# A change to a kernel

A Trainium2 kernel in Tile. Each change is traced through the code before it is run; then its result is given, and at the end why.

## The inputs

From the reference program:

~~~python
D_MODEL = 1024
BATCH = 1
SEQ = 512
DEPTH = 1
MLA_HEADS = 8
MLA_Q_RANK = 384
MLA_KV_RANK = 256
MLA_NOPE_DIM = 64
MLA_ROPE_DIM = 32
MLA_V_DIM = 64
MLA_QK_DIM = MLA_NOPE_DIM + MLA_ROPE_DIM
FOX_HEADS = 8
FOX_HEAD_DIM = 64
FOX_WIDTH = FOX_HEADS * FOX_HEAD_DIM
MIX_WIDTH = MLA_HEADS * MLA_V_DIM + FOX_WIDTH
ROPE_THETA = 10000.0
BLOCK_Q = 128
IN_SPLITS = (MLA_Q_RANK, MLA_KV_RANK, MLA_ROPE_DIM, FOX_WIDTH, FOX_WIDTH, FOX_WIDTH, FOX_HEADS)
IN_WIDTH = sum(IN_SPLITS)
PEER_HEADS = 8
N_KEYS = 128
N_EXPERTS = N_KEYS * N_KEYS
PEER_QDIM = 256
PEER_HALF = PEER_QDIM // 2
PEER_TOPK = 16
PEER_CHUNK = 64
EPS = 1e-6
kernel_name = "hybrid_mla_fox_peer_adaln_layer"
_drawn_inputs = setup_inputs
def setup_inputs(seed: int = 0) -> dict:
    key = jax.random.key(seed)
    ks = jax.random.split(key, 24)
    f32 = jnp.float32
    D = D_MODEL
    def nrm(k, shape, scale):
        return jax.random.normal(k, shape, f32) * scale
    def gain(k, n):
        return 1.0 + 0.02 * jax.random.normal(k, (n,), f32)
    x = jax.random.normal(ks[0], (BATCH, SEQ, D), f32)
    c = jax.random.normal(ks[1], (BATCH, D), f32)
    offset = jax.random.randint(ks[2], (BATCH, 1), 0, 1024, dtype=jnp.int32)
    positions = (offset + jnp.arange(SEQ, dtype=jnp.int32)[None, :]).astype(jnp.int32)
    return {
        "x": x,
        "c": c,
        "positions": positions,
        "w_ada": nrm(ks[3], (D, 6 * D), 0.5 * D ** -0.5),
        "b_ada": nrm(ks[4], (6 * D,), 0.01),
        "norm1_g": gain(ks[5], D),
        "w_in": nrm(ks[6], (D, IN_WIDTH), D ** -0.5),
        "mla_qa_g": gain(ks[7], MLA_Q_RANK),
        "mla_kva_g": gain(ks[8], MLA_KV_RANK),
        "w_uq": nrm(ks[9], (MLA_Q_RANK, MLA_HEADS * MLA_QK_DIM), MLA_Q_RANK ** -0.5),
        "w_ukv": nrm(ks[10], (MLA_KV_RANK, MLA_HEADS * (MLA_NOPE_DIM + MLA_V_DIM)), MLA_KV_RANK ** -0.5),
        "mla_q_g": gain(ks[11], MLA_QK_DIM),
        "mla_k_g": gain(ks[12], MLA_QK_DIM),
        "fox_q_g": gain(ks[13], FOX_HEAD_DIM),
        "fox_k_g": gain(ks[14], FOX_HEAD_DIM),
        "b_f": 2.0 + 0.5 * jax.random.normal(ks[15], (FOX_HEADS,), f32),
        "w_o": nrm(ks[16], (MIX_WIDTH, D), MIX_WIDTH ** -0.5),
        "norm2_g": gain(ks[17], D),
        "w_pq": nrm(ks[18], (D, PEER_HEADS * PEER_QDIM), D ** -0.5),
        "sub_keys": nrm(ks[19], (PEER_HEADS, 2, N_KEYS, PEER_HALF), PEER_HALF ** -0.5),
        "peer_u": nrm(ks[20], (N_EXPERTS, D), D ** -0.5),
        "peer_v": nrm(ks[21], (N_EXPERTS, D), PEER_HEADS ** -0.5),
    }
def setup_inputs(seed=0):
    import zlib
    import numpy as np
    out = dict(_drawn_inputs(seed))
    spreads = {}
    factors = {'b_ada': 5.929,
     'norm1_g': 8.0,
     'mla_qa_g': 8.0,
     'mla_kva_g': 8.0,
     'mla_q_g': 8.0,
     'mla_k_g': 8.0,
     'fox_q_g': 8.0,
     'fox_k_g': 8.0,
     'b_f': 4.512,
     'norm2_g': 6.703}
    for name, (base, spread) in spreads.items():
        noise = np.random.default_rng([zlib.crc32(name.encode()), seed]).standard_normal(out[name].shape)
        drawn = base * np.exp(spread * noise) if base else spread * noise
        out[name] = __import__('jax').numpy.asarray(drawn.astype(out[name].dtype))
    for name, factor in factors.items():
        out[name] = (out[name] * factor).astype(out[name].dtype)
    return out
~~~

## The kernel

This version passes the check below. Parts that the changes do not touch are left out, as marked.

~~~python
import math
from contextlib import ExitStack
import numpy as np
import concourse.bass as bass
import concourse.bacc as bacc
import concourse.tile as tile
from concourse import mybir
from concourse.bass_utils import run_bass_kernel_spmd
F32 = mybir.dt.float32
F32R = mybir.dt.float32r
F16 = mybir.dt.float16
I32 = mybir.dt.int32
U16 = mybir.dt.uint16
AF = mybir.ActivationFunctionType
OP = mybir.AluOpType
AX = mybir.AxisListType
PSUM = bass.MemoryType.PSUM
P = 128
S = 512
D = 1024
KD = D // P
NT = S // P
H = 8
QR, KVR, ND, RD, VD = 384, 256, 64, 32, 64
QK = ND + RD
FD = 64
EPS = 1e-6
NK = 128
TOPK = 16
NE = NK * NK
PAIRS = [(a, b) for a in range(TOPK) for b in range(TOPK) if (a + 1) * (b + 1) <= TOPK]
NP = len(PAIRS)
BIG = 1e30
SPARSE = 3
DENSE = [0, 1, 2]
ND_T = len(DENSE) * P
GT = 16
NG = ND_T // GT
GI = 8
GSCALE = 4096.0
OT = 8
AHEAD = 10
def pair_runs():
    runs, col, a = [], 0, 0
    while a < TOPK:
        nb = TOPK // (a + 1)
        a2 = a
        while a2 < TOPK and TOPK // (a2 + 1) == nb:
            a2 += 1
        runs.append((col, a, a2 - a, nb))
        col += (a2 - a) * nb
        a = a2
    return runs
def pipe(tasks, lag=1):
    live, tasks, n = [], iter(tasks), 0
    while True:
        t = next(tasks, None)
        if t is not None:
            live.append((n, t))
        elif not live:
            return
        for s, g in reversed(live):
            if (n - s) % lag == 0 and next(g, live) is live:
                live = [x for x in live if x[1] is not g]
        n += 1
        yield
class Layer:
    def __init__(self, ctx, tc, I, out):
        self.tc, self.nc, self.I, self.out = tc, tc.nc, I, out
        pool = lambda name, bufs=1, **k: ctx.enter_context(tc.tile_pool(name=name, bufs=bufs, **k))
        self.cp = pool("cp")
        self.w8p = pool("w8", 6)
        self.k4p = pool("k4", 23)
        self.k3p = pool("k3", 6)
        self.k2p = pool("k2", 7)
        self.wk = pool("wk", 2)
        self.ps = pool("ps", 8, space=PSUM)
        self.dr = pool("dr", 1, space=bass.MemoryType.DRAM)
    def bank(self, shape=(P, 512), name="bank"):
        return self.ps.tile(list(shape), F32, name=name, tag="bank")
    def k4(self, shape, name, dt=F32):
        return self.k4p.tile(list(shape), dt, name=name, tag="k4")
    def k3(self, shape, name, dt=F32):
        return self.k3p.tile(list(shape), dt, name=name, tag="k3")
    def k2(self, shape, name, dt=F32):
        return self.k2p.tile(list(shape), dt, name=name, tag="k2")
    def w8(self, shape, name, dt=F32):
        return self.w8p.tile(list(shape), dt, name=name, tag="w")
    def sm(self, shape, name, dt=F32, bufs=None):
        return self.wk.tile(list(shape), dt, name=name, tag=name, **({"bufs": bufs} if bufs else {}))
    def rsqrt(self, out, ss, n, inv):
        g = self.nc.gpsimd
        t = self.sm([P, 16], "rst", bufs=4)[:, :n]
        g.tensor_scalar(t, ss, inv, EPS, op0=OP.mult, op1=OP.add)
        g.tensor_tensor(out=out, in0=t, in1=self.mhalf[:, :n], op=OP.pow)
    def transposes(self, srcs, evac, rows=P):
        for j0 in range(0, len(srcs), 4):
            n = min(4, len(srcs) - j0)
            pb = self.bank()
            for j in range(n):
                self.nc.tensor.transpose(pb[:rows, j * P:(j + 1) * P], srcs[j0 + j], self.ident)
            evac(j0, n, pb[:rows, :n * P].rearrange("p (n t) -> p n t", n=n))
    def ecopy(self, dst, src, i=0):
        if i % 2:
            self.nc.vector.tensor_copy(dst, src)
        else:
            self.nc.scalar.copy(dst, src)
    def into(self, dst, i=0):
        return lambda j, n, p: self.ecopy(dst[:, j:j + n, :], p, i + j // 4)
    def scaled(self, dst, a, b=None):
        def f(j, n, p):
            for q in range(n):
                d, s, x = dst[:, j + q, :], p[:, q, :], j + q
                if x % 2:
                    if b is None:
                        self.nc.vector.tensor_scalar(d, s, a[:, x:x + 1], None, op0=OP.mult)
                    else:
                        self.nc.vector.tensor_scalar(d, s, a[:, x:x + 1], b[:, x:x + 1], op0=OP.mult, op1=OP.add)
                else:
                    self.nc.scalar.activation(d, s, AF.Identity, scale=a[:, x:x + 1],
                                              bias=0.0 if b is None else b[:, x:x + 1])
        return f
    def mm(self, pb, lhs, rhs, kd):
        for k in range(kd):
            self.nc.tensor.matmul(pb, lhs(k), rhs(k), start=(k == 0), stop=(k == kd - 1))
    def setup(self):
        nc, cp, I = self.nc, self.cp, self.I
        v = nc.vector
        self.csb = cp.tile([P, KD], F32, name="csb")
        nc.sync.dma_start(self.csb, I["c"])
        self.cols = cp.tile([P, 6 * KD], F32, name="cols")
        nc.sync.dma_start(self.cols, I["cols"])
        nc.scalar.activation(self.csb, self.csb, AF.Silu)
        self.x = [None] * NT
        self.mods = {}
        self.mhalf = cp.tile([P, 16], F32, name="mhalf")
        v.memset(self.mhalf, -0.5)
        jp = self.k4([P, P], "jp")
        nc.gpsimd.iota(jp, pattern=[[1, P]], base=0, channel_multiplier=-1, allow_small_or_imprecise_dtypes=True)
        self.ident = cp.tile([P, P], F32, name="ident")
        v.tensor_scalar(self.ident, jp, 0.0, None, op0=OP.is_equal)
        self.tri = cp.tile([P, P], F32, name="tri")
        v.tensor_scalar(self.tri, jp, 0.0, None, op0=OP.is_ge)
        self.ones = cp.tile([P, P], F32, name="ones")
        v.memset(self.ones, 1.0)
        self.mask = cp.tile([P, S], F32, name="mask")
        v.memset(self.mask, 0.0)
        v.tensor_scalar(self.mask[:, S - P:], jp, 0.0, BIG, op0=OP.is_gt, op1=OP.mult)
        self.io = cp.tile([P, P], F32, name="io")
        nc.gpsimd.iota(self.io, pattern=[[1, P]], base=0, channel_multiplier=0, allow_small_or_imprecise_dtypes=True)
        self.io16 = cp.tile([P, NK, OT], F16, name="io16")
        v.tensor_copy(self.io16, self.io[:, :, None].to_broadcast([P, NK, OT]))
        self.qcol_a = cp.tile([QK, 1], F32, name="qcol_a")
        self.qcol_b = cp.tile([FD + 2, 1], F32, name="qcol_b")
        g = cp.tile([ND, 4], F32, name="gcols")
        nc.sync.dma_start(g, I["gcols"])
        v.memset(self.qcol_a, -QK ** -0.5)
        v.memset(self.qcol_b, 1.0)
        v.memset(self.qcol_b[FD:FD + 1], -1.0)
        v.scalar_tensor_tensor(out=self.qcol_a[:ND], in0=g[:, 0:1], scalar=-QK ** -0.5, in1=g[:, 1:2],
                               op0=OP.mult, op1=OP.mult)
        v.scalar_tensor_tensor(out=self.qcol_b[:FD], in0=g[:, 2:3], scalar=-FD ** -0.5, in1=g[:, 3:4],
                               op0=OP.mult, op1=OP.mult)
        self.latg = cp.tile([P, 5], F32, name="latg")
        nc.sync.dma_start(self.latg, I["lat_g"])
        self.bf = cp.tile([P, H], F32, name="bf")
        nc.sync.dma_start(self.bf, I["b_f"].to_broadcast([P, H]))
        self.logf = [cp.tile([P, H], F32, name=f"logf{i}") for i in range(NT)]
        self.rope_tables()
    def rope_tables(self):
        nc, cp, I = self.nc, self.cp, self.I
        v = nc.vector
        hf = RD // 2
        n = NT * hf
        pos = cp.tile([P, NT], I32, name="pos")
        nc.sync.dma_start(pos, I["pos"])
        frq = cp.tile([P, hf], F32, name="frq")
        nc.sync.dma_start(frq, I["inv_freq"].to_broadcast([P, hf]))
        rg = self.k3([P, 2 * RD], "rg")
        nc.sync.dma_start(rg, I["rope_g"].to_broadcast([P, 2 * RD]))
        posf = cp.tile([P, NT], F32, name="posf")
        v.tensor_copy(posf, pos)
        work = self.k3([P, 5, n], "ropework")
        r, kf, rc, sn, cs = (work[:, j] for j in range(5))
        for i in range(NT):
            v.tensor_scalar(r[:, i * hf:(i + 1) * hf], frq, posf[:, i:i + 1], None, op0=OP.mult)
        magic = 1.5 * 2.0 ** 23
        v.tensor_scalar(kf, r, 1.0 / (2.0 * math.pi), magic, op0=OP.mult, op1=OP.add)
        v.tensor_scalar(kf, kf, magic, None, op0=OP.subtract)
        left = 2.0 * math.pi
        for _ in range(3):
            m, e = math.frexp(left)
            part = math.floor(m * 256) / 256 * 2.0 ** e
            left -= part
            v.scalar_tensor_tensor(out=r, in0=kf, scalar=-part, in1=r, op0=OP.mult, op1=OP.add)
        v.scalar_tensor_tensor(out=r, in0=kf, scalar=-float(np.float32(left)), in1=r, op0=OP.mult, op1=OP.add)
        top = 3.1415925
        v.tensor_scalar(rc, r, math.pi / 2, -2.0 * math.pi, op0=OP.is_gt, op1=OP.mult)
        v.scalar_tensor_tensor(out=rc, in0=r, scalar=math.pi / 2, in1=rc, op0=OP.add, op1=OP.add)
        for src, dst in ((r, sn), (rc, cs)):
            v.tensor_scalar(src, src, -top, top, op0=OP.max, op1=OP.min)
            nc.scalar.activation(dst, src, AF.Sin)
        sn, cs = (t.rearrange("p (a b) -> p a b", a=NT) for t in (sn, cs))
        self.rope = {}
        for j, name in enumerate("qk"):
            g1 = rg[:, j * RD:j * RD + hf][:, None, :].to_broadcast([P, NT, hf])
            g2 = rg[:, j * RD + hf:(j + 1) * RD][:, None, :].to_broadcast([P, NT, hf])
            c = cp.tile([P, NT, RD], F32, name="rc_" + name)
            s = cp.tile([P, NT, RD], F32, name="rs_" + name)
            v.tensor_tensor(out=c[:, :, :hf], in0=cs, in1=g1, op=OP.mult)
            v.tensor_tensor(out=c[:, :, hf:], in0=cs, in1=g2, op=OP.mult)
            v.scalar_tensor_tensor(out=s[:, :, :hf], in0=sn, scalar=-1.0, in1=g2, op0=OP.mult, op1=OP.mult)
            v.tensor_tensor(out=s[:, :, hf:], in0=sn, in1=g1, op=OP.mult)
            self.rope[name] = (c, s)
    def load(self, out, in_):
        with self.tc.issue_after(self.last_load.ins):
            self.nc.sync.dma_start(out, in_)
    def wload(self, src):
        kd, n = src.shape[1:]
        step = min(4, 2048 // n)
        parts = []
        for k in range(0, kd, step):
            w = self.w8([P, min(step, kd - k), n], "w")
            self.last_load = self.nc.sync.dma_start(w, src[:, k:min(kd, k + step), :])
            parts.append(w)
        return lambda k: parts[k // step][:, k % step, :]
    def mod_sums(self, w, n=KD):
        v = self.nc.vector
        acc = self.k3([P, 512], "macc")
        v.tensor_scalar(acc, w(0), self.csb[:, 0:1], None, op0=OP.mult)
        for k in range(1, n):
            v.scalar_tensor_tensor(out=acc, in0=w(k), scalar=self.csb[:, k:k + 1], in1=acc, op0=OP.mult, op1=OP.add)
        return acc
    def mod_cols(self, j, name, bias, gain=None, n=KD):
        nc = self.nc
        t = self.mods[name] = self.mods.get(name) or self.cp.tile([P, KD], F32, name=name)
        for half in range(2):
            w = self.wload(self.I["w_ada"][j, half])
            acc = self.mod_sums(w, n)
            yield
            pb = self.bank()
            cs = slice(half * 4, half * 4 + 4)
            for q in range(4):
                qs = slice(q * P, (q + 1) * P)
                for k in range(n, KD):
                    nc.tensor.matmul(pb[:, q:q + 1], w(k)[:, qs], self.csb[:, k:k + 1], start=(k == n), stop=False)
                nc.tensor.matmul(pb[:, q:q + 1], acc[:, qs], self.ones[:, 0:1], start=(n == KD), stop=True)
            nc.vector.tensor_tensor(out=t[:, cs], in0=pb[:, :4], in1=self.cols[:, bias * KD:][:, cs], op=OP.add)
            if gain is not None:
                nc.vector.scalar_tensor_tensor(out=t[:, cs], in0=t[:, cs], scalar=1.0,
                                               in1=self.cols[:, gain * KD:][:, cs], op0=OP.add, op1=OP.mult)
    def mod_row(self, j, name, row):
        nc = self.nc
        t = self.k4([P, D], name)
        self.mods[name] = t
        for half in range(2):
            c = slice(half * 512, (half + 1) * 512)
            b = self.k3([P, 512], name + "b")
            acc = self.mod_sums(self.wload(self.I["w_ada"][j, half]))
            self.load(b, self.I["rows"][row:row + 1, c].to_broadcast([P, 512]))
            yield
            pb = self.bank()
            nc.tensor.matmul(pb, self.ones, acc, start=True, stop=True)
            nc.vector.tensor_tensor(out=t[:, c], in0=pb, in1=b, op=OP.add)
    def normed_T(self, dst, x, a, b):
        nc = self.nc
        h = self.k4([P, D], "xn")
        ss, rstd = self.sm([P, 1], "nss"), self.sm([P, 1], "nrs")
        nc.scalar.activation(h, x, AF.Square, accum_out=ss)
        self.rsqrt(rstd, ss, 1, 1.0 / D)
        nc.vector.tensor_scalar(h, x, rstd, None, op0=OP.mult)
        yield
        self.transposes([h[:, k * P:(k + 1) * P] for k in range(KD)], self.scaled(dst, a, b))
    def weights(self, name, src=None):
        if name not in self.wt:
            self.wt[name] = self.wload(self.I[name] if src is None else src)
        return self.wt[name]
    def hidden(self, i, T):
        T["hT"] = self.k4([P, KD, P], "hT")
        x = self.k4([P, D], "x")
        if i < 2:
            self.nc.sync.dma_start(x, self.I["x"][i * P:(i + 1) * P, :])
        else:
            self.load(x, self.I["x"][i * P:(i + 1) * P, :])
        yield from self.normed_T(T["hT"], x, self.mods["a1"], self.mods["b1"])
    def latent_q(self, i, T):
        nc, v = self.nc, self.nc.vector
        w = self.weights("w_c0")
        pq = self.bank()
        self.mm(pq[:, :QR], lambda k: T["hT"][:, k, :], lambda k: w(k), KD)
        T["cl"] = cl = self.k3([P, QR + KVR], "cl")
        T["ssl"] = ss = self.sm([P, 3], "ssl", bufs=NT)
        rs = self.sm([P, 1], "rslq")
        nc.scalar.activation(cl[:, :QR], pq[:, :QR], AF.Square, accum_out=ss[:, 0:1], scale=QR ** -0.5)
        self.rsqrt(rs, ss[:, 0:1], 1, 1.0)
        v.tensor_scalar(cl[:, :QR], pq[:, :QR], rs, None, op0=OP.mult)
        yield
    def latent_k(self, i, T):
        nc, v = self.nc, self.nc.vector
        n1 = KVR + RD + H
        w = self.weights("w_c1")
        pk = self.bank()
# ... lines 303 to 339 left out
    def mla_tile(self, i, T):
# ... lines 341 to 344 left out
        HQ = H // 2
# ... lines 346 to 368 left out
        hf = RD // 2
# ... lines 370 to 388 left out
        self.head_transposes(T["Qa"], qa, QK, self.qcol_a)
    def head_transposes(self, dst, src, rows, gain):
        def ev(j, n, p):
            if gain is None:
                self.nc.vector.tensor_copy(dst[:, j:j + n, :], p)
            else:
                self.nc.scalar.activation(dst[:, j:j + n, :], p, AF.Identity, scale=gain)
        self.transposes([src[:, h, :] for h in range(H)], ev, rows)
# ... lines 397 to 414 left out
    def fox_v(self, i, T):
        w = self.weights("w_fv")
        pb = self.bank()
        self.mm(pb, lambda k: T["hT"][:, k, :], lambda k: w(k), KD)
        self.nc.scalar.copy(T["V"][:, 1].rearrange("p h d -> p (h d)"), pb)
        yield
    def head(self, i, T, g, h):
        nc, v = self.nc, self.nc.vector
        n = (i + 1) * P
        Q, K = (("Qa", "Ka"), ("Qb", "Kb"))[g]
        A = T[i].setdefault("att", {})
# ... lines 426 to 462 left out
    def heads(self, i, T):
        return [self.head(i, T, g, h) for g in range(2) for h in range(H)]
    def out_proj(self, i, T, half):
        nc = self.nc
        if half == 0:
# ... lines 468 to 474 left out
        nc.vector.tensor_tensor(out=t, in0=pb, in1=self.mods["g1"][:, cs], op=OP.mult)
        nc.gpsimd.tensor_tensor(out=self.x[i][:, cs], in0=self.x[i][:, cs], in1=t, op=OP.add)
        if half == 1:
            nc.sync.dma_start(self.xd[i], self.x[i])
        yield
    def queries(self, group, T, c):
        nc = self.nc
        n = len(group) * P
        G = T[group[0]]
# ... lines 484 to 495 left out
        for a in range(len(group)):
            pb = self.bank()
            for j in range(4):
                nc.tensor.matmul(pb[:, j * NK:(j + 1) * NK], qT[:, j, a * P:(a + 1) * P], keys[:, j, :],
                                 start=True, stop=True)
            i = group[a]
            sc = T[i]["sc", c] = self.k2([P, 4, NK], "sc")
            nc.scalar.copy(sc.rearrange("p a b -> p (a b)"), pb)
    def best(self, i, T, c):
        if c == 0:
            T["tv"] = self.sm([P, H, 2, TOPK], "tv", bufs=2)
            T["ti"] = self.sm([P, H, 2, TOPK], "ti", U16, bufs=2)
        for j in range(4):
            s2 = self.sm([P, NK], "sc2", bufs=1)
            h, z = 2 * c + j // 2, j % 2
            self.top16(T["sc", c][:, j, :], s2, T["tv"][:, h, z], T["ti"][:, h, z])
    def choose(self, i, T):
        ids, gate = (self.cp.tile([P, H, TOPK], dt, name=x + str(i)) for x, dt in (("ids", I32), ("gate", F32)))
        for hh in range(2):
            hs = slice(4 * hh, 4 * hh + 4)
            yield from self.select(T["tv"][:, hs], T["ti"][:, hs], ids[:, hs], gate[:, hs])
        self.chosen[i] = tuple(t.rearrange("p h k -> p (h k)") for t in (ids, gate))
    def hidden2(self, i, group, T):
        nc = self.nc
# ... lines 520 to 522 left out
        hT, a = T[group[0]]["h2T"], group.index(i)
        yield from self.normed_T(full, self.x[i], self.mods["a2"], self.mods["b2"])
        for q in range(2):
            nc.gpsimd.tensor_copy(hT[q][:, :, a * P:(a + 1) * P], full[:, q * 4:(q + 1) * 4, :])
        if i == SPARSE:
            self.h2 = self.k4([P, KD, P], "h2")
            self.transposes([full[:, k, :] for k in range(KD)], self.into(self.h2))
        else:
            nc.sync.dma_start(self.hd[i], full)
    def dense_h2(self):
        nc = self.nc
        self.hhi, self.hlo = ([self.k4([P, 2, ND_T], x, F32R) for _ in range(4)] for x in ("hhi", "hlo"))
        for i in DENSE:
            h = self.k4([P, KD, P], "h2r")
            nc.sync.dma_start(h, self.hd[i])
            t = DENSE.index(i) * P
            for q in range(4):
                hi, lo, src = self.hhi[q][:, :, t:t + P], self.hlo[q][:, :, t:t + P], h[:, 2 * q:2 * q + 2]
                nc.scalar.copy(hi, src)
                nc.vector.tensor_tensor(out=lo, in0=src, in1=hi, op=OP.subtract)
    def top16(self, src, scratch, vals, idx):
        v = self.nc.vector
        v.max(out=vals[:, :8], in_=src)
        v.max_index(out=idx[:, :8], in_max=vals[:, :8], in_values=src)
        v.match_replace(out=scratch, in_to_replace=vals[:, :8], in_values=src, imm_value=-3e38)
        v.max(out=vals[:, 8:], in_=scratch)
        v.max_index(out=idx[:, 8:], in_max=vals[:, 8:], in_values=scratch)
    def select(self, tv, ti, ids, gate):
        nc = self.nc
        v, g = nc.vector, nc.gpsimd
        R = 4
        t1 = self.sm([P, R, 2, TOPK], "tif")
        v.tensor_copy(t1.rearrange("p r z k -> p (r z k)"), ti.rearrange("p h z k -> p (h z k)"))
        v.tensor_scalar(t1[:, :, 0, :], t1[:, :, 0, :], float(NK), None, op0=OP.mult)
        cand, cid = self.sm([P, R, NP], "cand"), self.sm([P, R, NP], "cid")
        for eng, src, dst in ((v, tv, cand), (g, t1, cid)):
            for col, a, na, nb in pair_runs():
                for q in range(1 if nb == 1 else na):
                    n = na if nb == 1 else nb
                    i0 = src[:, :, 0, a:a + n] if nb == 1 else src[:, :, 0, a + q:a + q + 1].to_broadcast([P, R, n])
                    i1 = src[:, :, 1, 0:1].to_broadcast([P, R, n]) if nb == 1 else src[:, :, 1, :n]
                    c0 = col + q * n
                    eng.tensor_tensor(out=dst[:, :, c0:c0 + n], in0=i0, in1=i1, op=OP.add)
        yield
        ts, tp = self.sm([P, R, TOPK], "ts"), self.sm([P, R, TOPK], "tp", U16)
# ... lines 568 to 573 left out
        gs, tg = self.sm([P, R], "gs"), self.sm([P, R, TOPK], "tg")
        g.tensor_tensor(out=tg, in0=ts, in1=ts[:, :, 0:1].to_broadcast([P, R, TOPK]), op=OP.subtract)
        nc.scalar.activation(tg, tg, AF.Exp)
        for r in range(R):
# ... lines 578 to 580 left out
            yield
        v.tensor_copy(ids, idf)
        v.tensor_reduce(out=gs, in_=tg, axis=AX.X, op=OP.add)
        v.reciprocal(gs, gs)
        g.tensor_tensor(out=gate, in0=tg, in1=gs[:, :, None].to_broadcast([P, R, TOPK]), op=OP.mult)
    def gate_matrix(self, i, ids, gate):
        nc = self.nc
        v = nc.vector
        e = self.k3([P, 3, P], "e")
        ei = self.sm([P, 2, P], "ei", I32, bufs=1)
        v.tensor_scalar(ei[:, 0], ids, 7, None, op0=OP.logical_shift_right)
        v.tensor_scalar(ei[:, 1], ids, NK - 1, None, op0=OP.bitwise_and)
        v.tensor_copy(e[:, :2], ei)
        nc.scalar.activation(e[:, 2], gate, AF.Copy, scale=GSCALE)
        eT = self.k3([P, 3, P], "eT")
        pb = self.bank()
# ... lines 597 to 601 left out
        v.tensor_copy(e16[:, :3], eT[:, :3])
        v.tensor_tensor(out=e16[:, 3], in0=eT[:, 2], in1=e16[:, 2], op=OP.subtract)
        g16 = lambda t: t.rearrange("p (j t) -> p j t", t=OT)
        for c in range(P // GT):
            st = self.w8([P, NK, GT], "gst")
            for q in range(0, GT, OT):
                o12, hl = (self.k4([P, 2, NK, OT], x, F16) for x in ("o12", "ohl"))
                bc = lambda z: e16[:, z, c * GT + q:c * GT + q + OT][:, None, :].to_broadcast([P, NK, OT])
                v.tensor_tensor(out=o12[:, 0], in0=self.io16, in1=bc(0), op=OP.is_equal)
                v.tensor_tensor(out=o12[:, 1], in0=self.io16, in1=bc(1), op=OP.is_equal)
                v.tensor_tensor(out=hl[:, 0], in0=o12[:, 0], in1=bc(2), op=OP.mult)
                nc.gpsimd.tensor_tensor(out=hl[:, 1], in0=o12[:, 0], in1=bc(3), op=OP.mult)
                for t4 in range(0, OT, 4):
                    pb = self.bank()
                    for t in range(4):
                        for z in range(2):
                            nc.tensor.matmul(pb[:, t * P:(t + 1) * P], o12[:, 1, :, t4 + t], hl[:, z, :, t4 + t],
                                             start=(z == 0), stop=(z == 1))
                    nc.scalar.activation(st[:, :, q + t4:q + t4 + 4].rearrange("p i t -> p t i"),
                                         pb.rearrange("p (t i) -> p t i", t=4), AF.Copy, scale=1.0 / GSCALE)
                yield
            g = t0 // GT + c
            nc.sync.dma_start(self.G[:, :, g].rearrange("b j i t -> j b i t"), st.rearrange("j (b i) t -> j b i t", i=GI))
    def gather(self, table, ids, k):
        t = self.k4([P, D], "gat")
        self.nc.gpsimd.indirect_dma_start(out=t, out_offset=None, in_=self.I[table],
                                          in_offset=bass.IndirectOffsetOnAxis(ap=ids[:, k:k + 1], axis=0))
        return t
    def sparse_steps(self, ids, gate):
        nc = self.nc
        v = nc.vector
        n = H * TOPK
        a = self.cp.tile([P, n], F32, name="sact")
        w = self.cp.tile([P, n], F32, name="swgt")
        self.y = self.k4([P, D], "y")
        scr = self.k3([P, D], "scr", mybir.dt.bfloat16)
        h2 = self.h2.rearrange("p k t -> p (k t)")
        for b in range(0, n + TOPK, TOPK):
            for q in range(TOPK):
                if b < n:
                    k = b + q
                    u = self.gather("peer_u", ids, k)
                    v.tensor_tensor_reduce(out=scr, in0=u, in1=h2, op0=OP.mult, op1=OP.add, scale=1.0, scalar=0.0,
                                           accum_out=a[:, k:k + 1])
                    yield
                if b:
                    k = b - TOPK + q
                    t = self.gather("peer_v", ids, k)
                    if k == 0:
                        v.tensor_scalar(self.y, t, w[:, 0:1], None, op0=OP.mult)
                    else:
                        v.scalar_tensor_tensor(out=self.y, in0=t, scalar=w[:, k:k + 1], in1=self.y,
                                               op0=OP.mult, op1=OP.add)
                    yield
            if b < n:
                s = slice(b, b + TOPK)
                nc.scalar.activation(w[:, s], a[:, s], AF.Gelu_apprx_tanh)
                v.tensor_tensor(out=w[:, s], in0=w[:, s], in1=gate[:, s], op=OP.mult)
    def split(self, src, name):
        nc = self.nc
        hi, lo = self.k4(src.shape, name + "hi", F32R), self.k4(src.shape, name + "lo", F32R)
        nc.scalar.copy(hi, src)
        nc.vector.tensor_tensor(out=lo, in0=src, in1=hi, op=OP.subtract)
        return hi, lo
    def dense(self):
        self.ge = {}
        self.acc = None
        self.dense_h2()
        for b in range(AHEAD):
            self.dense_u(b)
            yield
        u = AHEAD
        for b in range(NK):
            self.dense_v(b)
            if u < NK and u < b + 3:
                self.dense_u(u)
                u += 1
            yield
    def dense_u(self, b):
        nc, I = self.nc, self.I
        pe = nc.tensor
        ut = self.k4([P, KD, P], "ut")
        self.load(ut, I["peer_uT"][b])
        uh, ul = self.split(ut, "u")
        pa = self.bank()
        A = pa[:, :ND_T]
        for k in range(KD):
            hh, hl = self.hhi[k // 2][:, k % 2, :], self.hlo[k // 2][:, k % 2, :]
            pe.matmul(A, uh[:, k, :], hh, start=(k == 0), stop=False)
            pe.matmul(A, uh[:, k, :], hl, start=False, stop=False)
            pe.matmul(A, ul[:, k, :], hh, start=False, stop=(k == KD - 1))
        if b < AHEAD:
            if b % 5 == 0:
                self.geb = self.w8([P, 5, ND_T], "ge5")
            self.ge[b] = self.geb[:, b % 5]
        else:
            if b % 2 == AHEAD % 2:
                self.geb = self.k3([P, 2, ND_T], "ge")
            self.ge[b] = self.geb[:, (b - AHEAD) % 2]
        nc.scalar.activation(self.ge[b], A, AF.Gelu_apprx_tanh)
    def dense_v(self, b):
        nc, I = self.nc, self.I
        if b % GI == 0:
            self.gt = [self.w8([P, NG // 2, GI, GT], "gt") for _ in range(2)]
            for z in range(2):
                nc.sync.dma_start(self.gt[z], self.G[b // GI, :, z * (NG // 2):(z + 1) * (NG // 2)])
        vt = self.k4([P, D], "vt")
        self.load(vt, I["peer_v"][b * P:(b + 1) * P, :])
        vh, vl = self.split(vt, "v")
        w = self.ge.pop(b)
        grp = lambda t: t.rearrange("p (z g t) -> p z g t", z=2, t=GT)
        for z in range(2):
            nc.vector.tensor_tensor(out=grp(w)[:, z], in0=grp(w)[:, z], in1=self.gt[z][:, :, b % GI, :], op=OP.mult)
        whl = self.k3([P, 2, ND_T], "whl", F32R)
        wh, wl = whl[:, 0], whl[:, 1]
        nc.scalar.copy(wh, w)
        nc.vector.tensor_tensor(out=wl, in0=w, in1=wh, op=OP.subtract)
        if self.acc is None:
            self.acc = [[self.bank(name="acc") for _ in range(2)] for _ in DENSE]
        for t in range(len(DENSE)):
            ts = slice(t * P, (t + 1) * P)
            for w, v in ((wh, vh), (wh, vl), (wl, vh)):
                for half in range(2):
                    nc.tensor.matmul(self.acc[t][half], w[:, ts], v[:, half * 512:(half + 1) * 512],
                                     start=(b == 0 and w is wh and v is vh), stop=(b == NK - 1 and w is wl))
    def finish(self, i, parts, g2):
        nc = self.nc
        y, x = self.k4([P, D], "fy"), self.k4([P, D], "fx")
        nc.sync.dma_start(x, self.xd[i])
        for half, p in enumerate(parts):
            cs = slice(half * 512, (half + 1) * 512)
            nc.vector.tensor_tensor(out=y[:, cs], in0=p, in1=g2[:, cs], op=OP.mult)
            nc.gpsimd.tensor_tensor(out=y[:, cs], in0=y[:, cs], in1=x[:, cs], op=OP.add)
        nc.sync.dma_start(self.out[i * P:(i + 1) * P, :], y)
    def build(self):
        nc = self.nc
        self.setup()
        T = [{} for _ in range(NT)]
        self.hd = {i: self.dr.tile([P, KD, P], F32, name=f"hd{i}") for i in DENSE}
        self.G = self.dr.tile([NK // GI, P, NG, GI, GT], F32, name="G")
        self.g2d = self.dr.tile([1, D], F32, name="g2d")
        self.xd = [self.dr.tile([P, D], F32, name=f"xd{i}") for i in range(NT)]
        self.chosen = {}
        def run(g):
            for _ in g:
                pass
        def base(group):
            self.wt = {}
            each = lambda f, *a: [f(i, T[i], *a) for i in group]
            return (each(self.latent_q) + each(self.latent_k) + each(self.fox_qk, 0) + each(self.mla_tile)
                    + each(self.fox_qk, 1) + each(self.fox_v))
        def hiddens(group):
            return [self.hidden(i, T[i]) for i in group]
        def outs(group):
            return [self.out_proj(i, T[i], half) for half in range(2) for i in group]
        def seconds(group):
            return [self.hidden2(i, group, T) for i in group]
        def scores(group):
            for i in range(4):
                yield self.queries(group, T, i)
        def gates(group):
            yield from self.choose(group, T)
            for i in group:
                if i in DENSE:
                    yield from self.gate_matrix(i, *self.chosen[i])
        def weave(main, fill, n):
            for _ in main:
                for _ in range(n):
                    next(fill, None)
            run(fill)
        def seq(*gs):
            for g in gs:
                yield from g
        def weave(main, fill, n, skip=0):
            for m, _ in enumerate(main):
                if m >= skip:
                    for _ in range(n):
                        next(fill, None)
            run(fill)
        def spread(g, n):
            for _ in g:
                for _ in range(n):
                    yield
        def tops(i):
            for c in range(4):
                self.best(i, T[i], c)
                yield
        def gates(i):
            yield from self.choose(i, T[i])
            if i in DENSE:
                yield from self.gate_matrix(i, *self.chosen[i])
        def spill():
            nc.sync.dma_start(self.g2d, self.mods["g2"][0:1, :])
            yield
        h0, h1 = hiddens([0, 1])
        self.mods["a1"], self.mods["b1"] = (self.cp.tile([P, KD], F32, name=x) for x in ("a1", "b1"))
        run(self.mod_cols(0, "b1", 0, n=4))
        next(h0)
        next(h1)
        run(self.mod_cols(1, "a1", 1, 4, n=4))
        run(h0)
        run(h1)
        weave(seq(pipe(base([0, 1]), 2), pipe(self.heads(0, T) + self.heads(1, T), 2)),
              seq(self.mod_row(2, "g1", 0), self.mod_cols(3, "b2", 2), self.mod_cols(4, "a2", 3, 5),
                  self.mod_row(5, "g2", 1), spill()), 1)
        self.wt = {}
        run(pipe(outs([0, 1]) + seconds([0, 1]), 2))
        weave(seq(*scores([0, 1])), spread(pipe([tops(0), tops(1)]), 4), 1, 6)
        run(pipe(hiddens([2, 3]), 1))
        fill = seq(gates(0), gates(1))
        weave(seq(pipe(base([2, 3]), 2), pipe(self.heads(2, T) + self.heads(3, T), 2)), fill, 1)
        self.wt = {}
        run(pipe(outs([2, 3]) + seconds([2, 3]), 2))
        weave(seq(*scores([2, 3])), spread(tops(2), 4), 1, 6)
        run(seq(gates(2), tops(3), gates(3)))
        dense = self.dense()
        sparse = self.sparse_steps(*self.chosen[SPARSE])
        n = 0
        for _ in dense:
            n += 1
            if n > AHEAD:
                for _ in range(2):
                    next(sparse, None)
        run(sparse)
        g2 = self.k4([P, D], "g2r")
        nc.sync.dma_start(g2, self.g2d.to_broadcast([P, D]))
        self.finish(SPARSE, [self.y[:, :512], self.y[:, 512:]], g2)
        for t, i in enumerate(DENSE):
            self.finish(i, self.acc[t], g2)
def layout(x, c, positions, w_ada, b_ada, norm1_g, w_in, mla_qa_g, mla_kva_g, w_uq, w_ukv, mla_q_g, mla_k_g,
           fox_q_g, fox_k_g, b_f, w_o, norm2_g, w_pq, sub_keys, peer_u, peer_v):
    A = np.ascontiguousarray
    a = lambda t: np.asarray(t)
    kp = lambda w: A(a(w).reshape(-1, P, w.shape[-1]).transpose(1, 0, 2))
    w_in = a(w_in)
    b = np.cumsum([0, QR, KVR, RD, H * FD, H * FD, H * FD, H])
    part = [w_in[:, b[j]:b[j + 1]] for j in range(7)]
    cols = lambda w, n: A(a(w).reshape(KD, P, -1, n).transpose(2, 1, 0, 3))
    kv = a(w_ukv).reshape(KVR, H, 2, ND).transpose(0, 2, 1, 3).reshape(KVR, 2 * H * ND)
    ba = a(b_ada).reshape(6, D)
    return {
        "x": A(a(x).reshape(S, D)),
        "c": A(a(c).reshape(KD, P).T),
        "pos": A(a(positions).astype(np.int32, copy=False).reshape(NT, P).T),
        "cols": A(np.concatenate([ba[0], ba[1], ba[3], ba[4], a(norm1_g), a(norm2_g)]).reshape(-1, P).T),
        "rows": A(ba[[2, 5]]),
        "w_ada": A(a(w_ada).reshape(KD, P, 6, 2, 512).transpose(2, 3, 1, 0, 4)),
        "w_c0": kp(part[0]),
        "w_c1": kp(np.concatenate([part[1], part[2], part[6]], axis=1)),
        "w_fq": kp(part[3]), "w_fk": kp(part[4]), "w_fv": kp(part[5]),
        "lat_g": A(np.concatenate([a(mla_qa_g), a(mla_kva_g)]).reshape(5, P).T),
        "w_uq": kp(a(w_uq)), "w_ukv": kp(kv),
        "gcols": A(np.stack([a(mla_q_g)[:ND], a(mla_k_g)[:ND], a(fox_q_g), a(fox_k_g)], axis=1)),
        "rope_g": A(np.concatenate([a(mla_q_g)[ND:], a(mla_k_g)[ND:]]).reshape(1, -1)),
        "inv_freq": (10000.0 ** (-np.arange(0, RD, 2, dtype=np.float32) / RD)).astype(np.float32).reshape(1, -1),
        "b_f": A(a(b_f).reshape(1, -1)),
        "w_o": cols(w_o, 512), "w_pq": cols(w_pq, 512),
        "keys": A(a(sub_keys).reshape(4, 4, NK, P).transpose(0, 3, 1, 2)),
        "peer_u": A(a(peer_u)), "peer_v": A(a(peer_v)),
        "peer_uT": A(a(peer_u).reshape(NK, NK, KD, P).transpose(0, 3, 2, 1)),
    }
def kernel(**inputs):
    arrays = layout(**inputs)
    nc = bacc.Bacc("TRN2", target_bir_lowering=False, num_devices=1)
    I = {n: nc.dram_tensor("in_" + n, v.shape, mybir.dt.from_np(v.dtype), kind="ExternalInput").ap()
         for n, v in arrays.items()}
    out = nc.dram_tensor("out_0", (S, D), F32, kind="ExternalOutput").ap()
    with tile.TileContext(nc) as tc, ExitStack() as ctx:
        Layer(ctx, tc, I, out).build()
    r = run_bass_kernel_spmd(nc, [{"in_" + n: v for n, v in arrays.items()}], core_ids=[0])
    return r.results[0]["out_0"].reshape(1, S, D)
~~~

## The check

Each version is built for the chip and then run in the instruction-level simulator with its race detector on. The run must end, and the outputs must be finite and agree with the reference within bounds. A version can fail by a data race, a semaphore race, a deadlock, NaN or inf, wrong values, a read of memory that it has not written, or a refusal by the build. The simulator fills memory that was never written with NaN and refuses most reads of bytes that still belong to an earlier tile. Tile gives a tile its slot at its first write; tiles of one tag take their slots in the order in which the code first writes them, while other ready work may be reordered; a deadlock over slots is found when the kernel is built. The race detector takes semaphore waits and drains, with what follows from them, as order. Queue order serves between TensorE's matmuls and transposes, except in the row-tile case below; on another engine it does not order a compute instruction's write after an earlier compute instruction's read, whatever the distance. It also counts as data races, when nothing orders them, two engines on one PSUM bank and 32-partition quadrant, reads included; two matmuls from different row tiles of one tiling mode into one bank and quadrant; and two Pool instructions in which different Q7 cores both read or both write the same 16 partitions, the cores being counted from each operand's start partition. A wait on an engine's compute instruction covers its earlier compute instructions. Most reads of SBUF or PSUM bytes last written under another tensor's name are refused, padding included.

## Change 1, to the kernel above

~~~diff
--- before.py
+++ after.py
@@ -39,7 +39,7 @@
 GI = 8
 GSCALE = 4096.0
 OT = 8
-AHEAD = 10
+AHEAD = 15
 def pair_runs():
     runs, col, a = [], 0, 0
     while a < TOPK:
@@ -129,7 +129,7 @@
         self.csb = cp.tile([P, KD], F32, name="csb")
         nc.sync.dma_start(self.csb, I["c"])
         self.cols = cp.tile([P, 6 * KD], F32, name="cols")
-        nc.sync.dma_start(self.cols, I["cols"])
+        nc.scalar.dma_start(self.cols, I["cols"])
         nc.scalar.activation(self.csb, self.csb, AF.Silu)
         self.x = [None] * NT
         self.mods = {}
@@ -153,7 +153,7 @@
         self.qcol_a = cp.tile([QK, 1], F32, name="qcol_a")
         self.qcol_b = cp.tile([FD + 2, 1], F32, name="qcol_b")
         g = cp.tile([ND, 4], F32, name="gcols")
-        nc.sync.dma_start(g, I["gcols"])
+        nc.scalar.dma_start(g, I["gcols"])
         v.memset(self.qcol_a, -QK ** -0.5)
         v.memset(self.qcol_b, 1.0)
         v.memset(self.qcol_b[FD:FD + 1], -1.0)
@@ -162,9 +162,9 @@
         v.scalar_tensor_tensor(out=self.qcol_b[:FD], in0=g[:, 2:3], scalar=-FD ** -0.5, in1=g[:, 3:4],
                                op0=OP.mult, op1=OP.mult)
         self.latg = cp.tile([P, 5], F32, name="latg")
-        nc.sync.dma_start(self.latg, I["lat_g"])
+        nc.scalar.dma_start(self.latg, I["lat_g"])
         self.bf = cp.tile([P, H], F32, name="bf")
-        nc.sync.dma_start(self.bf, I["b_f"].to_broadcast([P, H]))
+        nc.scalar.dma_start(self.bf, I["b_f"].to_broadcast([P, H]))
         self.logf = [cp.tile([P, H], F32, name=f"logf{i}") for i in range(NT)]
         self.rope_tables()
     def rope_tables(self):
@@ -173,11 +173,11 @@
         hf = RD // 2
         n = NT * hf
         pos = cp.tile([P, NT], I32, name="pos")
-        nc.sync.dma_start(pos, I["pos"])
+        nc.scalar.dma_start(pos, I["pos"])
         frq = cp.tile([P, hf], F32, name="frq")
-        nc.sync.dma_start(frq, I["inv_freq"].to_broadcast([P, hf]))
+        nc.scalar.dma_start(frq, I["inv_freq"].to_broadcast([P, hf]))
         rg = self.k3([P, 2 * RD], "rg")
-        nc.sync.dma_start(rg, I["rope_g"].to_broadcast([P, 2 * RD]))
+        nc.scalar.dma_start(rg, I["rope_g"].to_broadcast([P, 2 * RD]))
         posf = cp.tile([P, NT], F32, name="posf")
         v.tensor_copy(posf, pos)
         work = self.k3([P, 5, n], "ropework")
@@ -231,10 +231,10 @@
         for k in range(1, n):
             v.scalar_tensor_tensor(out=acc, in0=w(k), scalar=self.csb[:, k:k + 1], in1=acc, op0=OP.mult, op1=OP.add)
         return acc
-    def mod_cols(self, j, name, bias, gain=None, n=KD):
-        nc = self.nc
-        t = self.mods[name] = self.mods.get(name) or self.cp.tile([P, KD], F32, name=name)
-        for half in range(2):
+    def mod_cols(self, j, name, bias, gain=None, n=KD, halves=(0, 1)):
+        nc = self.nc
+        t = self.mods[name]
+        for half in halves:
             w = self.wload(self.I["w_ada"][j, half])
             acc = self.mod_sums(w, n)
             yield
@@ -539,7 +539,7 @@
             for q in range(4):
                 hi, lo, src = self.hhi[q][:, :, t:t + P], self.hlo[q][:, :, t:t + P], h[:, 2 * q:2 * q + 2]
                 nc.scalar.copy(hi, src)
-                nc.vector.tensor_tensor(out=lo, in0=src, in1=hi, op=OP.subtract)
+                nc.gpsimd.tensor_tensor(out=lo, in0=src, in1=hi, op=OP.subtract)
     def top16(self, src, scratch, vals, idx):
         v = self.nc.vector
         v.max(out=vals[:, :8], in_=src)
@@ -627,10 +627,11 @@
         self.nc.gpsimd.indirect_dma_start(out=t, out_offset=None, in_=self.I[table],
                                           in_offset=bass.IndirectOffsetOnAxis(ap=ids[:, k:k + 1], axis=0))
         return t
-    def sparse_steps(self, ids, gate):
+    def sparse_steps(self, i):
         nc = self.nc
         v = nc.vector
         n = H * TOPK
+        ids, gate = self.chosen[i]
         a = self.cp.tile([P, n], F32, name="sact")
         w = self.cp.tile([P, n], F32, name="swgt")
         self.y = self.k4([P, D], "y")
@@ -657,20 +658,20 @@
                 s = slice(b, b + TOPK)
                 nc.scalar.activation(w[:, s], a[:, s], AF.Gelu_apprx_tanh)
                 v.tensor_tensor(out=w[:, s], in0=w[:, s], in1=gate[:, s], op=OP.mult)
-    def split(self, src, name):
+    def split(self, src, name, eng):
         nc = self.nc
         hi, lo = self.k4(src.shape, name + "hi", F32R), self.k4(src.shape, name + "lo", F32R)
         nc.scalar.copy(hi, src)
-        nc.vector.tensor_tensor(out=lo, in0=src, in1=hi, op=OP.subtract)
+        eng.tensor_tensor(out=lo, in0=src, in1=hi, op=OP.subtract)
         return hi, lo
     def dense(self):
         self.ge = {}
         self.acc = None
         self.dense_h2()
+        u = AHEAD
         for b in range(AHEAD):
             self.dense_u(b)
             yield
-        u = AHEAD
         for b in range(NK):
             self.dense_v(b)
             if u < NK and u < b + 3:
@@ -682,7 +683,7 @@
         pe = nc.tensor
         ut = self.k4([P, KD, P], "ut")
         self.load(ut, I["peer_uT"][b])
-        uh, ul = self.split(ut, "u")
+        uh, ul = self.split(ut, "u", nc.gpsimd if b < AHEAD else nc.vector)
         pa = self.bank()
         A = pa[:, :ND_T]
         for k in range(KD):
@@ -707,7 +708,7 @@
                 nc.sync.dma_start(self.gt[z], self.G[b // GI, :, z * (NG // 2):(z + 1) * (NG // 2)])
         vt = self.k4([P, D], "vt")
         self.load(vt, I["peer_v"][b * P:(b + 1) * P, :])
-        vh, vl = self.split(vt, "v")
+        vh, vl = self.split(vt, "v", nc.vector)
         w = self.ge.pop(b)
         grp = lambda t: t.rearrange("p (z g t) -> p z g t", z=2, t=GT)
         for z in range(2):
@@ -772,12 +773,13 @@
         def seq(*gs):
             for g in gs:
                 yield from g
-        def weave(main, fill, n, skip=0):
+        def weave(main, fill, n, skip=0, every=1, rest=True):
             for m, _ in enumerate(main):
-                if m >= skip:
+                if m >= skip and (m - skip) % every == 0:
                     for _ in range(n):
                         next(fill, None)
-            run(fill)
+            if rest:
+                run(fill)
         def spread(g, n):
             for _ in g:
                 for _ in range(n):
@@ -794,16 +796,15 @@
             nc.sync.dma_start(self.g2d, self.mods["g2"][0:1, :])
             yield
         h0, h1 = hiddens([0, 1])
-        self.mods["a1"], self.mods["b1"] = (self.cp.tile([P, KD], F32, name=x) for x in ("a1", "b1"))
-        run(self.mod_cols(0, "b1", 0, n=4))
-        next(h0)
-        next(h1)
-        run(self.mod_cols(1, "a1", 1, 4, n=4))
-        run(h0)
-        run(h1)
+        for x in ("a1", "b1", "a2", "b2"):
+            self.mods[x] = self.cp.tile([P, KD], F32, name=x)
+        m = [f for half in range(2) for f in (self.mod_cols(0, "b1", 0, None, 6, (half,)),
+                                              self.mod_cols(1, "a1", 1, 4, 6, (half,)))]
+        for g in (m[0], m[1], m[0], h0, m[2], m[1], h1, m[3], m[2], m[3], h0, h1):
+            next(g, None)
         weave(seq(pipe(base([0, 1]), 2), pipe(self.heads(0, T) + self.heads(1, T), 2)),
-              seq(self.mod_row(2, "g1", 0), self.mod_cols(3, "b2", 2), self.mod_cols(4, "a2", 3, 5),
-                  self.mod_row(5, "g2", 1), spill()), 1)
+              spread(seq(self.mod_row(2, "g1", 0), self.mod_cols(3, "b2", 2), self.mod_cols(4, "a2", 3, 5),
+                  self.mod_row(5, "g2", 1), spill()), 2), 1)
         self.wt = {}
         run(pipe(outs([0, 1]) + seconds([0, 1]), 2))
         weave(seq(*scores([0, 1])), spread(pipe([tops(0), tops(1)]), 4), 1, 6)
@@ -813,15 +814,12 @@
         self.wt = {}
         run(pipe(outs([2, 3]) + seconds([2, 3]), 2))
         weave(seq(*scores([2, 3])), spread(tops(2), 4), 1, 6)
-        run(seq(gates(2), tops(3), gates(3)))
         dense = self.dense()
-        sparse = self.sparse_steps(*self.chosen[SPARSE])
-        n = 0
+        weave(gates(2), dense, 1, 0, 2, False)
+        sparse = seq(tops(3), gates(3), self.sparse_steps(SPARSE))
         for _ in dense:
-            n += 1
-            if n > AHEAD:
-                for _ in range(2):
-                    next(sparse, None)
+            for _ in range(2):
+                next(sparse, None)
         run(sparse)
         g2 = self.k4([P, D], "g2r")
         nc.sync.dma_start(g2, self.g2d.to_broadcast([P, D]))
~~~

### Trace

**Step 1, the hunks in order.**
- `AHEAD` 10 → 15: number of leading `dense_u` blocks, ge5 tiles (tag `w`), and the parity test for k3 `ge`.
- `cols`, `gcols`, `lat_g`, `b_f`, `pos`, `inv_freq`, `rope_g`: loads move from `nc.sync` to `nc.scalar`.
- `mod_cols`: new `halves`; `t = self.mods[name]` without creation.
- `dense_h2`: the `lo` subtract moves to gpsimd.
- `sparse_steps(i)`: looks up `self.chosen[i]` inside.
- `split`: engine argument, gpsimd for `dense_u` with b < 15.
- `dense`: `u = AHEAD` moves earlier.
- `weave`: `every`, `rest`.
- Prologue: a1/b1/a2/b2 created together, n=6, interleaved generators, fill spread by 2.
- Tail: `gates(2)` woven with `dense`; `tops(3)`, `gates(3)` and sparse steps follow inside the dense loop.

**Step 2, the Activation-queue loads.** Each still writes a whole new tile that later instructions read through Tile dependencies. The Trainium skill's DMA page allows plain DMAs from ACT as HWDGE. None casts: `pos` is I32 into I32, the rest F32. `nc.scalar.activation(self.csb, self.csb, AF.Silu)` reads `csb`, still loaded from sync, with a generated wait. Closed.

**Step 3, names in `mod_cols`.** Do `self.mods["a2"]` and `["b2"]` exist when reached? `for x in ("a1", "b1", "a2", "b2")` runs before any generator body; the bodies are lazy. The cp bytes are the same four [P, 8] tiles as before. `g1` and `g2` are created by `mod_row`, untouched.

**Step 4, the prologue by hand.** The list is m0 = b1 half 0, m1 = a1 half 0, m2 = b1 half 1, m3 = a1 half 1. Calls: m0 load and sum; m1 load and sum; m0 finish; h0 up to its yield; m2 load; m1 finish; h1 up to its yield; m3 load; m2 finish; m3 finish; h0 and h1 finish. Columns 0..3 and 4..7 of both tiles are written before the `scaled` reads. `next(g, None)` absorbs the endings, and `hidden` has just one yield, so no part is dropped.
Slots of tag `w`: `w_ada` gives step 4, so two 8192-byte parts per half. m0, m1, m2 fill 6; m3 needs two free again, and the last readers of m0's two were traced by the end of m0's finish. No cycle.
PSUM: n=6 gives matmuls k=6 with start, k=7, then `acc` with start False and stop True. Each column group ends before the next start clears the bank's bits, and finished data stay. Sum: k 0..5 on Vector, 6..7 on PE, all 8.

**Step 5, the spread fill.** There are 9 fill yields, doubled to 18; `rest=True` drains leftovers before `outs` reads g1. `macc` and the row-bias tile (k3, 6 slots) stay open over two main steps instead of one. Could k3 run out? Visible main users are two `cl` tiles; with these, four. Parts of `head`, `mla_tile` and `fox_qk` are left out. The matmul that releases `macc` depends on nothing from the main stream, so other ready work does not hold it back. No cycle is shown.

**Step 6, gates(2) against dense.** `select` yields 2 + 4, twice: 12. `gate_matrix` yields 8 × 2 = 16. With m = 0..27 and every=2, dense advances at 0, 2, ..., 26: 14 times, blocks 0..13. Would `dense_v(0)` be traced before all of G is written? It is the 16th step, needing m = 30, so the last `nc.sync.dma_start(self.G...)` is traced first by a margin of two steps. Two more yields in all would still leave it safe. The first step runs `dense_h2`, reading `hd[2]`, which `seconds([2, 3])` wrote earlier.

**Step 7, w slots in the tail.** ge5: 5·384·4 = 7680 bytes, under 8192. Tiles at b = 0, 5, 10 hold 3 of 6 slots; `gst` rotates through 3. Then gt takes 2, total 5. At b=8, new gt pair: one free slot plus ge5(0), released after b=4, and the old gt pair is done at b=7. No deadlock.

**Step 8, ge after 15.** u stays 15 until b=13 (15 < 16): `dense_u(15)`, parity 15 % 2 = 1 makes a new k3 tile, index 0; b=14 makes 16, index 1; b=15 makes 17, a new tile. u leads b by at least 2 before each `dense_v`, so `self.ge.pop(b)` always finds its block. At b=125 u=127 is made, index 0, and 128 stops it. k3: up to two ge, about two whl and `scr` fit 6.

**Step 9, k4 and PSUM.** Held k4: hhi/hlo 8, h2 1, y 1, leaving 13 for ut/uh/ul, vt/vh/vl, gathers and o12/ohl. The `acc` banks take 6 of 8; `tops` shows no bank, `choose` shows none, and `pa` uses the other two. `gate_matrix` banks are traced before `acc`.

**Step 10, late tile 3.** `seq(tops(3), gates(3), self.sparse_steps(SPARSE))` is lazy, and `ids, gate = self.chosen[i]` runs after `choose` stores it. `sc` of tile 3 holds four k2 slots of 7 over `gates(2)`; that order existed before, and dense writes no k2. `tv` has two slots, for tiles 2 and 3. Sparse has 4 + 12 + 256 steps; dense leaves 1 + 128 trips at two each, and `run(sparse)` finishes the rest before `finish`.

**Step 11, Pool subtracts.** Operands lie in SBUF, matching shapes [P, 2, 128] and [P, 8, 128], all starting at partition 0, so each Q7 core meets only its own partitions. No PSUM is touched. Is an F32R output permitted there? The Trainium skill states no ban; it says elementwise Pool work is fp32, and lo = src − hi is a small correction, so rounding differences stay tiny. Waits on Act's `hi` come from Tile.

**Step 12, weighing.** No fault was found. The riskiest access is `dense_v(0)` reading G; `weave(gates(2), dense, 1, 0, 2, False)` exhausts `gates(2)` after only 14 dense steps and closes it. Residual doubt lies in the F32R Pool output and the k3 slots in unseen parts. The forecast is that the version passes.

Verdict before the run: it passes the check (chance of passing: 83 in 100).

### Result

The version passed the check.

## Why change 1 passed

A near version read memory that it had not written, or went out of bounds:

~~~text
RuntimeError: Attempt to read data for sbuf tensor b1_164 (id: 35) accessed memory that's uninitialized
~~~

From that version to this one:

~~~diff
--- before.py
+++ after.py
@@ -799,6 +799,8 @@
         for x in ("a1", "b1", "a2", "b2"):
             self.mods[x] = self.cp.tile([P, KD], F32, name=x)
-        run(pipe([self.mod_cols(0, "b1", 0, None, 6, (0,)), self.mod_cols(1, "a1", 1, 4, 6, (0,)), h0, h1,
-                  self.mod_cols(0, "b1", 0, None, 6, (1,)), self.mod_cols(1, "a1", 1, 4, 6, (1,))], 1))
+        m = [f for half in range(2) for f in (self.mod_cols(0, "b1", 0, None, 6, (half,)),
+                                              self.mod_cols(1, "a1", 1, 4, 6, (half,)))]
+        for g in (m[0], m[1], m[0], h0, m[2], m[1], h1, m[3], m[2], m[3], h0, h1):
+            next(g, None)
         weave(seq(pipe(base([0, 1]), 2), pipe(self.heads(0, T) + self.heads(1, T), 2)),
               spread(seq(self.mod_row(2, "g1", 0), self.mod_cols(3, "b2", 2), self.mod_cols(4, "a2", 3, 5),
~~~

The order of the prologue generators is the riskiest place. Each `mod_cols` now fills only the halves it is given: half 0 writes columns 0..3 and half 1 writes columns 4..7. The resumed `h0` runs `self.scaled(dst, a, b)`, which reads all eight columns of both a1 and b1. Nothing but code order puts every write first.

`for g in (m[0], m[1], m[0], h0, m[2], m[1], h1, m[3], m[2], m[3], h0, h1)` resumes `m[2]` and `m[3]` before the second `h0`, so both half 1 writes are traced ahead of the reads.

The near version gave `pipe` the order m0, m1, h0, h1, then the two half 1 generators, with lag 1. Counting by hand, tick 2 starts h0 and finishes a1 half 0. Tick 3 starts h1 and finishes h0, while b1 half 1 only enters at tick 4. Columns 4..7 of b1 were unwritten when read. The message names `b1_164` and uninitialized memory; column 4, an even index taken by the Activation branch, is the likely first one.

The deciding rule is the check's: no read of memory not yet written. Tile orders a read after writes already traced, and does not supply a later one. A chip run of the near version is not run.

The trace in hindsight. The forecast was right. Step 4 decided it: "Columns 0..3 and 4..7 of both tiles are written before the `scaled` reads", which is exactly what the near version broke. Two claims are too strong, though neither changes the forecast. Step 8 says that u leads b by at least 2 before each `dense_v`; before `dense_v(127)` u is 128, a lead of 1, and the block is still there. Step 5 says that the matmul that releases `macc` depends on nothing from the main stream; its `pb` takes a slot of tag `bank`, which the main stream shares, so it can wait for a bank to be released there. Recounted: 28 yields in `gates(2)` give 14 dense steps, and `dense_v(0)` is the 16th; 15 + 128 − 14 = 129 trips remain. Step 12 named the read of G as the riskiest access; it too holds. Steps 5, 6, 9 and 10 lean partly on left-out lines (`select`, `gate_matrix`, `head`, `mla_tile`, `fox_qk`). The pass settles, for build and simulator, the F32R output on Pool and the k3 slots; on a chip neither is run.

To carry over. When one producer is split into parts and interleaved with its consumers, list the resume order and check that every part of the tile is written before the first consumer resumes past its yield. Under Tile a read traced before its write is not made to wait for that write.
